# Filler matmuls added on the tensor engine between the router-logit matmuls

A Trainium2 kernel in raw Bass, reviewed for correctness before it was run.

## The reference

~~~python
import math
import jax, jax.numpy as jnp
from jax import lax
import numpy as np
D_MODEL = 1024
BATCH = 1
SEQ = 256
DEPTH = 2
N_A_LAYERS = DEPTH // 2
N_B_LAYERS = DEPTH - N_A_LAYERS
N_DENSE_LAYERS = (DEPTH + 1) // 2
N_MOE_LAYERS = DEPTH // 2
N_META = 16
RG_BLOCK_WIDTH = 128
D_RNN = (4 * D_MODEL // 3) // RG_BLOCK_WIDTH * RG_BLOCK_WIDTH
N_RG_BLOCKS = D_RNN // RG_BLOCK_WIDTH
CONV_WIDTH = 4
RG_C = 8.0
N_HEADS = D_MODEL // 64
QK_NOPE = 64
QK_ROPE = 32
V_HEAD = 64
KV_LORA = D_MODEL // 4
Q_LORA = 3 * D_MODEL // 8
ROPE_THETA = 10000.0
Q_BLOCK = 128
D_FF = 3 * D_MODEL
N_EXPERTS = 8
TOP_K = 2
E_FF = 7 * D_MODEL // 2
RMS_EPS = 1e-6
kernel_name = "yoco_rglru_mla_moe_hybrid"
def rms_norm(x, gain):
    xf = x.astype(jnp.float32)
    y = xf * lax.rsqrt(jnp.mean(xf * xf, axis=-1, keepdims=True) + RMS_EPS) * gain.astype(jnp.float32)
    return y.astype(x.dtype)
def rope_tables(t_len):
    pos = jnp.arange(t_len, dtype=jnp.float32)
    inv = ROPE_THETA ** (-jnp.arange(0, QK_ROPE, 2, dtype=jnp.float32) / QK_ROPE)
    ang = pos[:, None] * inv[None, :]
    return jnp.cos(ang), jnp.sin(ang)
def apply_rope(x, cos, sin):
    xf = x.astype(jnp.float32)
    x1, x2 = jnp.split(xf, 2, axis=-1)
    out = jnp.concatenate([x1 * cos - x2 * sin, x2 * cos + x1 * sin], axis=-1)
    return out.astype(x.dtype)
def _lru_combine(e1, e2):
    a1, b1 = e1
    a2, b2 = e2
    return a1 * a2, a2 * b1 + b2
def rglru_block(u, w_in, conv_w, conv_b, ga_w, ga_b, gx_w, gx_b, lam, w_out):
    b, t, _ = u.shape
    y, xr = jnp.split(u @ w_in, 2, axis=-1)
    xp = jnp.pad(xr, ((0, 0), (CONV_WIDTH - 1, 0), (0, 0)))
    xc = conv_b + sum(xp[:, k:k + t] * conv_w[k] for k in range(CONV_WIDTH))
    xb = xc.reshape(b, t, N_RG_BLOCKS, RG_BLOCK_WIDTH)
    r = jax.nn.sigmoid(jnp.einsum('btnc,ncd->btnd', xb, ga_w).reshape(b, t, D_RNN) + ga_b)
    ig = jax.nn.sigmoid(jnp.einsum('btnc,ncd->btnd', xb, gx_w).reshape(b, t, D_RNN) + gx_b)
    log_a = -RG_C * r.astype(jnp.float32) * jax.nn.softplus(-lam.astype(jnp.float32))
    a = jnp.exp(log_a)
    bx = jnp.sqrt(-jnp.expm1(2.0 * log_a)) * (ig * xc).astype(jnp.float32)
    _, hs = lax.associative_scan(_lru_combine, (a, bx), axis=1)
    return (jax.nn.gelu(y) * hs.astype(u.dtype)) @ w_out
def shared_latent_kv(h, kv_norm, w_dkv, latent_norm, w_ukv, cos, sin):
    b, t, _ = h.shape
    u = rms_norm(h, kv_norm)
    ckv, k_rope = jnp.split(u @ w_dkv, [KV_LORA], axis=-1)
    ckv = rms_norm(ckv, latent_norm)
    kv = (ckv @ w_ukv).reshape(b, t, N_HEADS, QK_NOPE + V_HEAD)
    k_nope, v = jnp.split(kv, [QK_NOPE], axis=-1)
    k_rope = apply_rope(k_rope, cos, sin)
    return k_nope, k_rope, v
def mla_block(u, k_nope, k_rope, v, w_dq, q_norm, w_uq, w_o, cos, sin):
    b, t, _ = u.shape
    cq = rms_norm(u @ w_dq, q_norm)
    q = (cq @ w_uq).reshape(b, t, N_HEADS, QK_NOPE + QK_ROPE)
    q_nope, q_rope = jnp.split(q, [QK_NOPE], axis=-1)
    q_rope = apply_rope(q_rope, cos[:, None, :], sin[:, None, :])
    n_blk = -(-t // Q_BLOCK)
    pad = n_blk * Q_BLOCK - t
    padt = lambda z: jnp.pad(z, [(0, 0), (0, pad)] + [(0, 0)] * (z.ndim - 2))
    q_nope, q_rope, kn, kr, vv = padt(q_nope), padt(q_rope), padt(k_nope), padt(k_rope), padt(v)
    scale = (QK_NOPE + QK_ROPE) ** -0.5
    neg = jnp.finfo(jnp.float32).min
    outs = []
    for blk in range(n_blk):
        s0, e = blk * Q_BLOCK, (blk + 1) * Q_BLOCK
        s = (jnp.einsum('bqhd,bkhd->bhqk', q_nope[:, s0:e], kn[:, :e])
             + jnp.einsum('bqhr,bkr->bhqk', q_rope[:, s0:e], kr[:, :e])).astype(jnp.float32) * scale
        mask = jnp.arange(s0, e)[:, None] >= jnp.arange(e)[None, :]
        p = jax.nn.softmax(jnp.where(mask, s, neg), axis=-1).astype(vv.dtype)
        outs.append(jnp.einsum('bhqk,bkhd->bqhd', p, vv[:, :e]))
    o = jnp.concatenate(outs, axis=1)[:, :t].reshape(b, t, N_HEADS * V_HEAD)
    return o @ w_o
def swiglu(u, w_gate_up, w_down):
    g, up = jnp.split(u @ w_gate_up, 2, axis=-1)
    return (jax.nn.silu(g) * up) @ w_down
def moe_swiglu(u, router_w, router_b, w_gate_up, w_down):
    b, t, d = u.shape
    tok = u.reshape(b * t, d)
    logits = (tok @ router_w).astype(jnp.float32) + router_b.astype(jnp.float32)
    probs = jax.nn.softmax(logits, axis=-1)
    top_p, top_i = lax.top_k(probs, TOP_K)
    top_p = top_p / jnp.sum(top_p, axis=-1, keepdims=True)
    gate = jnp.sum(jax.nn.one_hot(top_i, N_EXPERTS, dtype=jnp.float32) * top_p[..., None], axis=1)
    y = jnp.zeros_like(tok)
    for ex in range(N_EXPERTS):
        y = y + gate[:, ex:ex + 1].astype(tok.dtype) * swiglu(tok, w_gate_up[ex], w_down[ex])
    return y.reshape(b, t, d)
def setup_inputs(seed: int = 0) -> dict:
    key = jax.random.key(seed)
    ks = iter(jax.random.split(key, 48))
    nrm = lambda shape, fan_in: jax.random.normal(next(ks), shape, jnp.float32) * (fan_in ** -0.5)
    gain = lambda shape: 1.0 + 0.02 * jax.random.normal(next(ks), shape, jnp.float32)
    small = lambda shape, s=0.02: s * jax.random.normal(next(ks), shape, jnp.float32)
    na, nb, nd, nm = N_A_LAYERS, N_B_LAYERS, N_DENSE_LAYERS, N_MOE_LAYERS
    a_c = jax.random.uniform(next(ks), (na, D_RNN), jnp.float32, 0.9, 0.999)
    a_base = a_c ** (1.0 / RG_C)
    lam = jnp.log(a_base) - jnp.log1p(-a_base)
    return {
        "x": jax.random.normal(next(ks), (BATCH, SEQ, D_MODEL), jnp.float32),
        "meta_tokens": jax.random.normal(next(ks), (N_META, D_MODEL), jnp.float32),
        "a_pre_norm": gain((na, D_MODEL)),
        "a_w_in": nrm((na, D_MODEL, 2 * D_RNN), D_MODEL),
        "a_conv_w": nrm((na, CONV_WIDTH, D_RNN), CONV_WIDTH),
        "a_conv_b": small((na, D_RNN)),
        "a_gate_a_w": nrm((na, N_RG_BLOCKS, RG_BLOCK_WIDTH, RG_BLOCK_WIDTH), RG_BLOCK_WIDTH),
        "a_gate_a_b": small((na, D_RNN)),
        "a_gate_x_w": nrm((na, N_RG_BLOCKS, RG_BLOCK_WIDTH, RG_BLOCK_WIDTH), RG_BLOCK_WIDTH),
        "a_gate_x_b": small((na, D_RNN)),
        "a_lambda": lam,
        "a_w_out": nrm((na, D_RNN, D_MODEL), D_RNN),
        "a_post_norm": gain((na, D_MODEL)),
        "kv_norm": gain((D_MODEL,)),
        "kv_w_dkv": nrm((D_MODEL, KV_LORA + QK_ROPE), D_MODEL),
        "kv_latent_norm": gain((KV_LORA,)),
        "kv_w_ukv": nrm((KV_LORA, N_HEADS * (QK_NOPE + V_HEAD)), KV_LORA),
        "b_pre_norm": gain((nb, D_MODEL)),
        "b_w_dq": nrm((nb, D_MODEL, Q_LORA), D_MODEL),
        "b_q_norm": gain((nb, Q_LORA)),
        "b_w_uq": nrm((nb, Q_LORA, N_HEADS * (QK_NOPE + QK_ROPE)), Q_LORA),
        "b_w_o": nrm((nb, N_HEADS * V_HEAD, D_MODEL), N_HEADS * V_HEAD),
        "b_post_norm": gain((nb, D_MODEL)),
        "f_pre_norm": gain((nd, D_MODEL)),
        "f_w_gate_up": nrm((nd, D_MODEL, 2 * D_FF), D_MODEL),
        "f_w_down": nrm((nd, D_FF, D_MODEL), D_FF),
        "f_post_norm": gain((nd, D_MODEL)),
        "m_pre_norm": gain((nm, D_MODEL)),
        "m_router_w": nrm((nm, D_MODEL, N_EXPERTS), D_MODEL),
        "m_router_b": small((nm, N_EXPERTS), 0.01),
        "m_w_gate_up": nrm((nm, N_EXPERTS, D_MODEL, 2 * E_FF), D_MODEL),
        "m_w_down": nrm((nm, N_EXPERTS, E_FF, D_MODEL), E_FF),
        "m_post_norm": gain((nm, D_MODEL)),
    }
def reference(x, meta_tokens,
              a_pre_norm, a_w_in, a_conv_w, a_conv_b, a_gate_a_w, a_gate_a_b, a_gate_x_w, a_gate_x_b,
              a_lambda, a_w_out, a_post_norm,
              kv_norm, kv_w_dkv, kv_latent_norm, kv_w_ukv,
              b_pre_norm, b_w_dq, b_q_norm, b_w_uq, b_w_o, b_post_norm,
              f_pre_norm, f_w_gate_up, f_w_down, f_post_norm,
              m_pre_norm, m_router_w, m_router_b, m_w_gate_up, m_w_down, m_post_norm):
    b = x.shape[0]
    h = jnp.concatenate([jnp.broadcast_to(meta_tokens.astype(x.dtype)[None], (b, N_META, x.shape[2])), x], axis=1)
    t = h.shape[1]
    cos, sin = rope_tables(t)
    k_nope = k_rope = v = None
    for layer in range(DEPTH):
        if layer < N_A_LAYERS:
            i = layer
            mix = rglru_block(rms_norm(h, a_pre_norm[i]), a_w_in[i], a_conv_w[i], a_conv_b[i],
                              a_gate_a_w[i], a_gate_a_b[i], a_gate_x_w[i], a_gate_x_b[i],
                              a_lambda[i], a_w_out[i])
            h = h + rms_norm(mix, a_post_norm[i])
        else:
            if layer == N_A_LAYERS:
                k_nope, k_rope, v = shared_latent_kv(h, kv_norm, kv_w_dkv, kv_latent_norm, kv_w_ukv, cos, sin)
            i = layer - N_A_LAYERS
            mix = mla_block(rms_norm(h, b_pre_norm[i]), k_nope, k_rope, v,
                            b_w_dq[i], b_q_norm[i], b_w_uq[i], b_w_o[i], cos, sin)
            h = h + rms_norm(mix, b_post_norm[i])
        j = layer // 2
        if layer % 2 == 0:
            ff = swiglu(rms_norm(h, f_pre_norm[j]), f_w_gate_up[j], f_w_down[j])
            h = h + rms_norm(ff, f_post_norm[j])
        else:
            ff = moe_swiglu(rms_norm(h, m_pre_norm[j]), m_router_w[j], m_router_b[j], m_w_gate_up[j], m_w_down[j])
            h = h + rms_norm(ff, m_post_norm[j])
    return h[:, N_META:]
_drawn_inputs = setup_inputs
def setup_inputs(seed=0):
    import zlib
    import numpy as np
    out = dict(_drawn_inputs(seed))
    spreads = {}
    factors = {'a_gate_a_b': 4.531, 'b_q_norm': 8.0, 'm_post_norm': 6.145}
    for name, (base, spread) in spreads.items():
        noise = np.random.default_rng([zlib.crc32(name.encode()), seed]).standard_normal(out[name].shape)
        drawn = base * np.exp(spread * noise) if base else spread * noise
        out[name] = __import__('jax').numpy.asarray(drawn.astype(out[name].dtype))
    for name, factor in factors.items():
        out[name] = (out[name] * factor).astype(out[name].dtype)
    return out
~~~

## The kernel before

This version passed the check below.

Parts that the change does not touch are left out, as marked.

~~~python
from contextlib import ExitStack
import numpy as np
import concourse.bass as bass
from concourse import mybir
ALU = mybir.AluOpType
ACT = mybir.ActivationFunctionType
F32 = mybir.dt.float32
F32R = mybir.dt.float32r
I32 = mybir.dt.int32
AX_X = mybir.AxisListType.X
P = 128
D = 1024
KD = D // P
META, SEQ = 16, 256
T = META + SEQ
XB = [(0, 128), (128, 128), (256, 16)]
TB = [(META, 128), (META + 128, 128)]
NB = len(TB)
KB = [(0, META)] + TB
KX = META + P + META + P
SW = 448
ALL, REAL = slice(0, T), slice(META, T)
RNN = 1280
RB = RNN // P
HB = RB // 2
CONV = 4
HEADS, NOPE, ROPE, VD = 16, 64, 32, 64
QK = NOPE + ROPE
LORA, QLORA = 256, 384
KL, KQ = LORA // P, QLORA // P
FF = 3072
KF = FF // P
NE, TOPK = 8, 2
EF = 3584
NT = 512
KE = EF // P
GROUP = 32
BIG, SMALL = 0, 1
CAPS = (96, 64)
NGS = tuple(cap // GROUP for cap in CAPS)
PAIRS = NE // 2
CAP = CAPS[BIG]
ROUNDS = -(-SEQ // CAP)
EPS = 1e-6
CHUNK = 2048
FIRST_PIECE = 13
RAW, SPLIT = 6, 3
LAG = 3
BANKS = 6
PARAM = {}
# ... lines 51 to 56 left out
NPARAM = _n
CONST = {}
_n = 0
for _name, _w in (("ident", P), ("ones", P), ("tri", P), ("iota", P), ("valid", NB), ("expert", 3 * NE),
                  ("mask0", META + 128), ("mask1", T), ("cos", T), ("sin", T)):
    CONST[_name] = (_n, _n + _w)
    _n += _w
NCONST = _n
# ... lines 65 to 78 left out
PLAN = chunk_plan()
CH = {(name, j): n for n, (name, j, _) in enumerate(PLAN)}
NC0 = len(PLAN)
PAIRED = CH[("dqr", 0)]
def landings(n):
    return n // RAW + 1 + (n >= PAIRED and n % RAW == PAIRED % RAW)
TURNED_IN = ((6, 7, 5), (0, 1, 2))
BACK = ((2, 5), (6, 7))
SECTIONS = ((0, 512), (2048, 384))
PLACE = [{(n, g): divmod(ng * n + g, 4) for n in range(4) for g in range(ng)} for ng in NGS]
# ... lines 89 to 94 left out
EPLAN = expert_chunks()
EC = len(EPLAN)
RING, RING_RAW, RING_OWN = 17 * CHUNK, 6 * CHUNK, 5 * CHUNK
RING_ENDS = (RING_RAW, RING_RAW + RING_OWN, RING)
WORDS = [4 * SECTIONS[u][1] if kind != "down" else CHUNK for kind, u, _ in EPLAN]
# ... lines 100 to 109 left out
OFFSETS = ring_offsets()
LANDINGS = EC // 2
GATE_END, UP_END = (7, 23), (15, 31)
DOWN = 4 * KD
# ... lines 114 to 120 left out
TURNED = ((), (0, 1, 2), (3, 4, 5), (6, 7))
QUERIES = [[] for _ in range(HEADS)]
# ... lines 123 to 125 left out
OLD_ROWS = {HEADS - 3: [(0, 0), (0, 1)], HEADS - 2: [(1, 0), (1, 1)]}
# ... lines 127 to 153 left out
TILES = tile_plan()
TN = {(name, j): n for n, (name, j, _) in enumerate(TILES)}
EMPTIED = [sum(x[2] == TILES[n][2] for x in TILES[:n + 1]) for n in range(len(TILES))]
NORMS = [("a", KD), ("ao", KD), ("f", KD), ("fo", KD), ("b", KD), ("ckv", KL), ("cq", KQ)]
NORM = {name: i for i, (name, _) in enumerate(NORMS)}
PARTS = [("a", KD), ("f", KD), ("kv", KD), ("b", KD), ("ckv", KL), ("cq", KQ), ("o", KD)]
PART = {name: sum(k for _, k in PARTS[:i]) for i, (name, _) in enumerate(PARTS)}
NORMED = {name: n - PART["ckv"] for name, n in PART.items()}
WIDE = {"cq": REAL}
DECAYS = [(0, 0, 3), (0, 3, 5), (1, 5, 8), (1, 8, RB)]
GELUS = [(0, 4), (4, 6), (6, 8), (8, RB)]
ADDED = {name: (i + 1) * (KD - 2) for i, name in enumerate(("ao", "f", "fo", "b"))}
RES = {"ao": 0, "fo": KD}
SQ = {"f": 0, "b": KD, "m": 2 * KD}
# ... lines 168 to 192 left out
def yoco_kernel(nc, w, params, consts, gain_rows, x_tok, out):
    with ExitStack() as ctx:
        def sb(name, shape, dt=F32, stack=None):
            return (stack or ctx).enter_context(nc.sbuf_tensor(name, shape, dt))
        def sem(name):
            return ctx.enter_context(nc.semaphore(name))
        par = sb("par", [P, NPARAM])
        con = sb("con", [P, NCONST])
        small = sb("small", [P, 256])
        gw = sb("gw", [P, KD, NE])
# ... lines 203 to 205 left out
        banks = [ctx.enter_context(nc.psum_tensor(f"bank{i}", [P, 512], F32)) for i in range(8)]
# ... lines 207 to 209 left out
        def cn(name):
            a, b = CONST[name]
            return con[:, a:b]
        ident, ones, eps = cn("ident"), cn("ones"), pr("eps")
        body = ExitStack()
        raw, w_hi, w_lo = [None] * RAW, [None] * SPLIT, [None] * SPLIT
# ... lines 216 to 268 left out
        SC = [(0, META, META + P), (META + P + 16, 0, KX)]
# ... lines 270 to 297 left out
        gain_row = nc.dram_tensor("gain_row", (1, D), F32, kind="Internal").ap()
# ... lines 299 to 356 left out
        FIRST = PLAN[0][2] // 2
# ... lines 358 to 394 left out
        CASTS = {8: (0, 0), 9: (0, 1), 11: (1, 0), 12: (1, 1), 14: (2, 0), 15: (2, 1)}
        LOWS = {10: (0, 0), 11: (0, 1), 13: (1, 0), 14: (1, 1), 16: (2, 0), 17: (2, 1)}
        NEW_ROWS = [(TN[("b_out", (3, 1))] + 1 + i) % BANKS for i in range(2 * NB)]
        step = {}
        EH_PAIR, EH_BEFORE = 2 * sum(NGS), (0, 2 * NGS[BIG])
        EA_PAIR, EA_BEFORE = 2 * (sum(NGS) - 2), (0, 2 * (NGS[BIG] - 1))
        block = ctx.enter_context(nc.Block())
        @block.tensor
        def _(pe):
# ... lines 404 to 440 left out
            def sum_added(name, at=ALL):
                pe.wait_ge(sq_added, ADDED[name])
                nc.tensor.matmul(banks[6 + NORM[name] % 2][:, at], ones, sq[:, 0, at], start=True, stop=False)
            def sum_taken(name):
                sum_added(name)
# ... lines 446 to 451 left out
            def turn_tokens(name, src, c):
                ps = bank_of(name, c)
                for b, (t0, n) in enumerate(XB):
                    last = nc.tensor.transpose(ps[:, t0:t0 + n], src[0:n, b, c * P:(c + 1) * P], ident[0:n, 0:n])
                mark(last, ("tile", TN[(name, c)]))
            pe.wait_ge(warm_zeroed, 1)
            pe.wait_ge(in_x[0], 16)
            for _ in range(7):
                nc.tensor.matmul(banks[7][:, 0:256], warm[:, 0:P], warm[:, P:], start=True, stop=True)
            pe.wait_ge(in_ident, 16)
            for b in range(3):
# ... lines 463 to 470 left out
            def gates(half):
                wa, wx = chunk("ga", half), chunk("gx", half)
                for m in range(half * HB, half * HB + HB):
                    pe.wait_ge(xc_lo_done, m + 1)
                    for name, wc, key in (("r", wa, "ga"), ("i", wx, "gx")):
                        ps = bank_of(name, m)
                        last = product(ps[:, 0:T], [x[:, m % HB, :] for x in wc], (xc_hi[:, m, :], xc_lo[:, m, :]), True, True)
                        mark(last, ("tile", TN[(name, m)]),
                             *([("chunk", CH[(key, half)])] if m % HB == HB - 1 else []))
            def first_two_tiles():
                ps = [bank_of("xr", m) for m in range(2)]
                wc = split_views(0, w_hi), split_views(0, w_lo)
                pe.wait_ge(first_lo, 1)
                for k in range(KD):
                    if k == KD // 2:
                        pe.wait_ge(lo_done, 1)
                    pe.wait_ge(act_lo, PART["a"] + k + 1)
                    for m in range(2):
                        last = product(ps[m][:, ALL], [x[:, k, P * m:P * m + P] for x in wc], [x[:, k, :] for x in u],
                                       k == 0, k == KD - 1)
                        if k == KD - 1:
                            mark(last, ("tile", TN[("xr", m)]), *([("chunk", 0)] if m else []))
            for j in range(4):
                if j == 0:
                    first_two_tiles()
                else:
                    two_tiles("xr", j)
                for c in TURNED[j]:
                    turn_tokens("hT", x_in, c)
            gates(0)
            two_tiles("xr", 4)
            two_tiles("y", 0)
            gates(1)
            for j in range(1, RB // 2):
                wc = chunk("y", j)
                for m in (2 * j, 2 * j + 1):
                    columns_tile("y", m, wc, P * (m % 2), u, KD, P, *([("chunk", CH[("y", j)])] if m % 2 else []))
            def keep_busy(n, bank=6):
                for _ in range(n):
                    nc.tensor.matmul(banks[bank][:, :], ident, con[:, 0:NT], start=True, stop=True)
            pe.wait_ge(in_const, 16)
            for m in range(KD):
                columns_tile("a_out", m, chunk("a_out", m), 0, (xc_hi, xc_lo), RB, P, ("chunk", CH[("a_out", m)]),
                             ready=None if m else z_lo)
            sum_added("ao")
            sum_emptied("ao", "a_out", KD - 1, sq[:, KD - 1, :])
            keep_busy(4)
            def blocks_outside(tiles):
                ps = [bank_of(name, m) for name, m, _, _, _, _, _, _ in tiles]
                for k in range(KD):
                    for o, (name, m, wc, c0, act, at, ready, keys) in zip(ps, tiles):
                        pe.wait_ge(act_lo, ready(k))
                        last = product(o[:, at], [x[:, k, c0:c0 + P] for x in wc], [x[:, k, at] for x in act],
                                       k == 0, k == KD - 1)
                        if k == KD - 1:
                            mark(last, ("tile", TN[(name, m)]), *keys)
            wg, wu = chunk("f_gate", 0), chunk("f_up", 0)
            blocks_outside([(name, m, wc, P * m, u, ALL, lambda k: PART["f"] + k + 1,
                             [("chunk", CH[(key, 0)])] if m else [])
                            for name, key, wc in (("f_g", "f_gate", wg), ("f_u", "f_up", wu)) for m in range(2)])
            sum_taken("f")
            for j in range(1, KF // 2):
                for name, key in (("f_g", "f_gate"), ("f_u", "f_up")):
                    wc = chunk(key, j)
                    for m in (2 * j, 2 * j + 1):
                        columns_tile(name, m, wc, P * (m % 2), u, KD, P, *([("chunk", CH[(key, j)])] if m % 2 else []))
            for q in range(KD // 2):
                ps = [bank_of("f_down", 2 * q + i) for i in range(2)]
                for r in range(3):
                    wc = chunk("f_down", 3 * q + r)
                    if q == 0:
                        pe.wait_ge(flo_done, KD * (r + 1))
                    for i in range(2):
                        for k in range(KD):
                            f = KD * r + k
                            last = product(ps[i][:, 0:T], [x[:, k, P * i:P * i + P] for x in wc],
                                           (hid_hi[:, f, :], hid_lo[:, f, :]), f == 0, f == KF - 1)
                        if r == 2:
                            mark(last, ("tile", TN[("f_down", 2 * q + i)]),
                                 *([("chunk", CH[("f_down", 3 * q + r)])] if i else []))
                    if r < 2:
                        mark(last, ("chunk", CH[("f_down", 3 * q + r)]))
            sum_added("fo")
            sum_emptied("fo", "f_down", KD - 1, sq[:, KD - 1, :])
            keep_busy(4)
            ub = (ub_hi, ub_lo)
            wk, wq = chunk("dkv", 0), chunk("dq", 0)
            blocks_outside([("ckv", m, wk, P * m, u, ALL, lambda k: PART["kv"] + 2 * k + 1,
                             [("chunk", CH[("dkv", 0)])] if m else []) for m in range(KL)] +
                           [("cq", m, wq, P * m, ub, REAL, lambda k: PART["kv"] + 2 * k + 2,
                             [("chunk", CH[("dq", 0)])] if m else []) for m in range(2)])
            sum_taken("b")
            (q_hi, r_hi), (q_lo, r_lo) = chunk("dqr", 0)
            columns_tile("cq", 2, (q_hi, q_lo), 0, ub, KD, P, at=REAL)
            columns_tile("krope", 0, (r_hi, r_lo), 0, u, KD, QK, ("chunk", CH[("dqr", 0)]))
            for k in range(KL):
                pe.wait_ge(latent_sq, k + 1)
                sum_block("ckv", sq[:, k, :], k)
            for k in range(KQ):
                pe.wait_ge(latent_sq, KL + k + 1)
                sum_block("cq", sq[:, KL + k, REAL], k)
            pe.wait_ge(act_lo, PART["ckv"] + KL)
            for half in range(2):
                wc = chunk("ukv", half)
                for m in range(4 * half, 4 * half + 4):
                    columns_tile("kn", m, wc, P * (m % 4), (ckv_hi, ckv_lo), KL, at=slice(0, KX))
                for b, (t0, n) in enumerate(KB):
                    ps = bank_of("v", (b, half))
                    for k in range(KL):
                        last = product(ps[:, :], [x[:, k, t0:t0 + P] for x in (ckv_hi, ckv_lo)],
                                       [x[:, k, 512:1024] for x in wc], k == 0, k == KL - 1)
                    mark(last, ("tile", TN[("v", (b, half))]), *([("chunk", CH[("ukv", half)])] if b == 2 else []))
            def scores(h):
                ps = bank_of("s", h)
                for b in range(NB):
                    c, k0, kn = SC[b]
                    last = nc.tensor.matmul(ps[:, c:c + kn], qT[h // 4 % 2][:, h % 4, P * b:P * b + P], kT[:, h, k0:k0 + kn],
                                            start=True, stop=True)
                mark(last, ("tile", TN[("s", h)]))
            def turn_probs(h):
                pe.wait_ge(prob_done, h + 1)
                ps = bank_of("pt", h)
                p = s_sb[:, h % 4, :]
                for i, c in enumerate((0, SC[1][0] + META, SC[1][0] + META + P + META, P)):
                    last = nc.tensor.transpose(ps[:, P * i:P * i + P], p[:, c:c + P], ident)
                mark(last, ("tile", TN[("pt", h)]))
            def weigh_pair(h):
                ps = banks[6 + h // 2 % 2]
                if h >= 4:
                    pe.wait_ge(act_lo, PART["o"] + h // 2 - 1)
                pe.wait_ge(emptied["A"], EMPTIED[TN[("pt", h + 1)]])
                two = [(ps[VD * i:VD * i + VD, :], pT[:, (h + i) % 4, :], slice(VD * (h + i), VD * (h + i) + VD)) for i in range(2)]
                for o, p, c in two:
                    nc.tensor.matmul(o[:, 0:2 * P], v_tok[:, 0, c], p[:, 0:2 * P], start=True, stop=False)
                for o, p, c in two:
                    nc.tensor.matmul(o[:, P:2 * P], v_tok[:, 1, c], p[:, 2 * P:3 * P], start=False, stop=False)
                for b in range(NB):
                    for o, p, c in two:
                        last = nc.tensor.matmul(o[:, P * b:P * b + P], v_meta[:, b, c], p[:, 3 * P:4 * P], start=False,
                                                stop=(b == 1))
                mark(last, ("weighed", h), ("weighed", h + 1))
            pe.wait_ge(act_lo, PART["cq"] + KQ)
            def queries(g, parts=(0, 1, 2, 3)):
                wc = chunk("uq", g)
                for i in parts:
                    name, m = (("qn", 2 * g), ("qn", 2 * g + 1), ("qro", g), ("qsw", g))[i]
                    columns_tile(name, m, wc, P * i, (cq_hi, cq_lo), KQ, P, *([("chunk", CH[("uq", g)])] if i == 3 else []),
                                 at=REAL)
            queries(0)
            queries(1, (0, 1))
            for h in range(HEADS):
                g = h // 4
                if h % 4 == 0:
                    pe.wait_ge(emptied["A"], EMPTIED[TN[("qn", 2 * g + 1)]])
                    pe.wait_ge(qrope_done, g + 1)
                    pe.wait_ge(krope_copied, 3)
                scores(h)
                for group, part in QUERIES[h]:
                    queries(group, (part,))
                if h >= LAG:
                    turn_probs(h - LAG)
                if h >= LAG + 3 and (h - LAG) % 2 == 1:
                    weigh_pair(h - LAG - 3)
            def turn_old(b, half):
                ps = bank_of("h_old", (b, half))
                t0, n = TB[b]
                for i in range(4):
                    last = nc.tensor.transpose(ps[:, P * i:P * i + P], hT[:, 4 * half + i, t0:t0 + n], ident)
                mark(last, ("tile", TN[("h_old", (b, half))]))
            for h in range(HEADS - LAG, HEADS):
                turn_probs(h)
                for b, half in OLD_ROWS.get(h, ()):
                    turn_old(b, half)
                if (h - HEADS) % 2 == 1:
                    weigh_pair(h - 3)
            weigh_pair(HEADS - 2)
            for j in range(4):
                wc = chunk("b_out", j)
                for b, (t0, n) in enumerate(TB):
                    ps = bank_of("b_out", (j, b))
                    for k in range(KD):
                        if j == 0 and b == 0:
                            pe.wait_ge(act_lo, PART["o"] + k + 1)
                        last = product(ps[:, 0:256], [x[:, k, t0:t0 + n] for x in u], [x[:, k, :] for x in wc],
                                       k == 0, k == KD - 1)
                    mark(last, ("tile", TN[("b_out", (j, b))]), *([("chunk", CH[("b_out", j)])] if b else []))
            pe.wait_ge(gw_done, 1)
            for b in range(NB):
                for half in range(2):
                    pe.wait_ge(h_new, 2 * b + half + 1)
                    ps = banks[NEW_ROWS[2 * b + half]]
                    for i in range(4):
                        c = NT * half + P * i
                        last = nc.tensor.transpose(ps[:, P * i:P * i + P], h_tok[:, b, c:c + P], ident)
                    mark(last, ("h_new", b, half))
            zeros = cn("mask1")[:, 0:NB * NE]
            nc.tensor.matmul(banks[6][:, 0:NB * NE], ones, zeros, start=True, stop=False)
            for b, (t0, n) in enumerate(TB):
                for k in range(KD):
                    pe.wait_ge(*((hT_by_dve if k >= 4 else hT_by_act), b + 1))
                    nc.tensor.matmul(banks[6][:, NE * b:NE * b + NE], hT[:, k, t0:t0 + n], gw[:, k, :],
                                     start=False, stop=False)
            last = nc.tensor.matmul(banks[6][:, 0:NB * NE], ones, zeros, start=False, stop=True)
            mark(last, "logits")
            keep_busy(2, 4)
            pe.wait_ge(assigned, 1)
            a = rt[:, 0, :]
            nc.tensor.matmul(banks[7][:, 0:NB * NE], cn("tri"), a, start=True, stop=False)
            mark(nc.tensor.matmul(banks[7][:, NE:NB * NE], ones, a[:, 0:NE], start=False, stop=True), "positions")
            nc.tensor.matmul(banks[6][:, 0:NE], ones, a[:, 0:NE], start=True, stop=False)
            mark(nc.tensor.matmul(banks[6][:, 0:NE], ones, a[:, NE:NB * NE], start=False, stop=True), "totals")
            pe.wait_ge(u_done, 2 * NB)
            pe.wait_ge(sel_done, 1)
            for k in range(KD):
                for b in range(NB):
                    last = nc.tensor.matmul(banks[4 + k // 4][:, CAP * (k % 4):CAP * (k % 4) + CAP],
                                            u_tok[:, b, P * k:P * k + P], sel[:, b, :], start=(b == 0), stop=(b == NB - 1))
                if k % 4 == 3:
                    mark(last, ("first_x", k // 4))
            pe.wait_ge(rounds_ready, 1)
            rounds = pe.value_load(rounds_i[0:1, 0:1], min_val=1, max_val=ROUNDS)
            base = step["loop"] = count[0]
            def expert(it, kind):
                ex, ng, place = 2 * it + kind, NGS[kind], PLACE[kind]
                def emark(ins, *keys):
                    mark(ins, *(("e", kind) + key for key in keys))
                def landed_chunk(c):
                    pe.wait_ge(ring_landed[c % LANDINGS], ex * 32 + 16 * (c // LANDINGS + 1))
                    return ring_piece(kind, c)
                def strip(q, t, width):
                    return banks[q][GROUP * t:GROUP * t + GROUP, 0:width]
                def group(g):
                    return slice(GROUP * g, GROUP * g + GROUP)
                def turn(u, q):
                    pe.wait_ge(eh_done, it * EH_PAIR + EH_BEFORE[kind] + ng * u + q + 1)
                    if u == 0 and q == 0:
                        pe.wait_ge(y_left, ex + 1)
                        pe.wait_ge(y_right, ex * 3 + 3)
                        if kind == SMALL:
                            pe.wait_ge(scatter_added, it * 4 + 8)
                    parts = SECTIONS[u][1] // P
                    for i in range(parts):
                        last = nc.tensor.transpose(banks[TURNED_IN[u][q]][:, P * i:P * i + P],
                                                   e_h[:, q, bass.ds(i, P, step=parts)], ident)
                    emark(last, ("turned", u, q))
                def turn_gated():
                    pe.wait_ge(gated_done, ex + 1)
                    if kind == SMALL:
                        pe.wait_ge(scatter_added, it * 4 + 8)
                    for b in range(NB):
                        last = nc.tensor.transpose(banks[5][0:CAP, P * b:P * b + P], gated_sel[:, b, :], ident)
                    emark(last, ("gated",))
                def gather_x(half):
                    pe.wait_ge(sel_done, ex + 2)
                    for f in range(4):
                        c = NT * half + P * f
                        for b in range(NB):
                            last = nc.tensor.matmul(banks[3 + half][:, CAP * f:CAP * f + CAP], u_tok[:, b, c:c + P],
                                                    sel[:, b, :], start=(b == 0), stop=(b == NB - 1))
                    emark(last, ("x", half))
                def scatter():
                    pe.wait_ge(y_left, ex + 1)
                    pe.wait_ge(y_right, ex * 3 + 3)
                    pe.wait_ge(selT_done, ex + 2)
                    for n in range(2):
                        for b in range(NB):
                            ps = banks[BACK[n][b]]
                            nc.tensor.matmul(ps[:, :], selT[BIG][0:CAP, b, :], y_big[0:CAP, NT * n:NT * n + NT],
                                             start=True, stop=False)
                            last = nc.tensor.matmul(ps[:, :], selT[SMALL][0:CAP, b, :], y_small[0:CAP, NT * n:NT * n + NT],
                                                    start=False, stop=True)
                            emark(last, ("scattered", NB * n + b))
                def weigh(q, t, block, g, n, w, start, stop):
                    u, tile, i = block
                    bank, at = place[(tile, g)]
                    return nc.tensor.matmul(strip(q, t, NT), eT[u][:, bank, P * i + GROUP * at:P * i + GROUP * at + GROUP],
                                            w[:, n, :], start=start, stop=stop)
                for c, (kind_of, u, part) in enumerate(EPLAN):
                    w = landed_chunk(c)
                    if kind_of != "down":
                        if c == 0:
                            pe.wait_ge(x_by_act, ex * 4 + 4)
                            if kind == BIG:
                                pe.wait_ge(scatter_added, it * 4 + 4)
                        if c == 4:
                            pe.wait_ge(x_by_dve, ex * 4 + 4)
                        if c == GATE_END[1] - 7:
                            pe.wait_ge(silu_done, it * EH_PAIR + EH_BEFORE[kind] + ng)
                        if c == UP_END[0] - 7 and kind == BIG:
                            pe.wait_ge(selT_done, ex + 2)
                        if c == UP_END[1] - 7 and kind == BIG:
                            pe.wait_ge(eT_by_act, it * EA_PAIR + EA_BEFORE[kind] + ng - 1)
                        if c == UP_END[1] - 7:
                            pe.wait_ge(eh_done, it * EH_PAIR + EH_BEFORE[kind] + ng)
                        width = SECTIONS[u][1]
                        for n in range(4):
                            for g in range(ng):
                                q, t = place[(n, g)]
                                last = nc.tensor.matmul(strip(q + 3 * (kind_of == "up"), t, width), x_T[:, part, group(g)],
                                                        w[:, width * n:width * n + width],
                                                        start=(part == 0), stop=(part == KD - 1))
                    else:
                        d = c - DOWN
                        if d in (0, 8):
                            pe.wait_ge(eT_by_act, it * EA_PAIR + EA_BEFORE[kind] + (ng - 1) * (1 + d // 8))
                            pe.wait_ge(eT_by_dve, ex * 2 + 1 + d // 8)
                        rows2 = w.rearrange("p (r n c) -> p r n c", r=2, n=2)
                        start, stop = d == 0, c == EC - 1
                        in_six = ((0, 0), (1, 0), (2, 0), (0, 1)) if kind == BIG else ((0, 0), (1, 0), (0, 1), (1, 1))
                        for r, block in enumerate(part):
                            for t, (g, n) in enumerate(in_six):
                                last = weigh(6, t, (u, *block), g, n, rows2[:, r], start and r == 0, stop and r == 1)
                        if kind == BIG:
                            for r, block in enumerate(part):
                                for g in (1, 2):
                                    last = weigh(7, 2 * r + g - 1, (u, *block), g, 1, rows2[:, r], start, stop)
                    emark(last, ("chunk", c))
                    if c == 3 and kind == SMALL:
                        scatter()
                    if c == GATE_END[1] - 6:
                        for q in range(ng):
                            turn(0, q)
                    if c == DOWN + 1:
                        for q in range(ng):
                            turn(1, q)
                        for half in range(2):
                            gather_x(half)
                        turn_gated()
            with pe.Fori(0, rounds) as r:
                with nc.Fori(0, PAIRS, engines=(mybir.EngineType.PE,), hint_back_edge=True) as e:
                    it = r * PAIRS + e
                    expert(it, BIG)
                    expert(it, SMALL)
            step["per_pair"] = count[0] - base
            last_ex = rounds * NE
            pe.wait_ge(selT_done, last_ex + 2)
            for n in range(2):
                if n == 0:
                    pe.wait_ge(y_left, last_ex + 1)
                else:
                    pe.wait_ge(y_right, last_ex * 3 + 3)
                for b in range(NB):
                    mark(nc.tensor.matmul(banks[2 * n + b][:, :], selT[SMALL][0:CAP, b, :],
                                          y_small[0:CAP, NT * n:NT * n + NT],
                                          start=True, stop=True), ("last_scattered", 2 * n + b))
        def at(eng, *key):
            eng.wait_ge(pe_done, step[key if len(key) > 1 else key[0]])
        def at_tile(eng, name, j):
            at(eng, "tile", TN[(name, j)])
            return banks[TN[(name, j)] % BANKS]
        def at_expert(eng, it, kind, *key):
            eng.wait_ge(pe_done, it * step["per_pair"] + step[("e", kind) + key])
        def at_final(eng, rounds, *key):
            eng.wait_ge(pe_done, rounds * (PAIRS * step["per_pair"]) + (step[key if len(key) > 1 else key[0]] - step["per_pair"]))
        def slot_free(eng, n):
            if n >= SPLIT:
                at(eng, "chunk", n - SPLIT)
        @block.sync
        def _(sp):
            for b, (t0, n) in enumerate(XB):
                sp.dma_start(x_in[0:n, b, :], x_tok[t0:t0 + n, :]).then_inc(in_x[b], 16)
            sp.dma_start(par[:], params).then_inc(in_par, 16)
            sp.dma_start(con[:, 0:2 * P], consts[:, 0:2 * P]).then_inc(in_ident, 16)
            for n, (name, j, cols) in enumerate(PLAN):
                if n == RAW:
                    sp.dma_start(con[:, 2 * P:], consts[:, 2 * P:]).then_inc(in_const, 16)
                if n >= RAW:
                    sp.wait_ge(lo_done, n - RAW + 1)
                src = source(name, j)
                if name == "dqr":
                    rope = raw[n % RAW][:, KD * P:cols].rearrange("p (k n) -> p k n", k=KD)
                    sp.dma_start(rope, w_dkv[:, :, LORA:LORA + ROPE]).then_inc(landed[n % RAW], 16)
                    cols = KD * P
                sp.dma_start(raw[n % RAW][:, 0:cols].rearrange("p (k n) -> p k n", k=src.shape[1]), src)\
                    .then_inc(landed[n % RAW], 16)
            def ring_free(it, kind, c, first):
                d = used_before(kind, c)
                if d >= 0:
                    at_expert(sp, it, d // EC, "chunk", d % EC)
                elif not first:
                    sp.wait_ge(pe_done, it * step["per_pair"] + (step[("e", (d + 2 * EC) // EC, "chunk", d % EC)] - step["per_pair"]))
                elif c < RAW:
                    sp.wait_ge(lo_done, NC0 - RAW + c + 1)
                elif c < RAW + RING_OWN // CHUNK:
                    at(sp, "weighed", HEADS - 1)
                else:
                    at(sp, "chunk", min(NC0 - SPLIT + (c - RAW - RING_OWN // CHUNK) // 2, NC0 - 1))
            def expert_loads(it, kind, e, first=False):
                up = w["m_w_gate_up"][0, bass.ds(e, 1)].rearrange("a (k p) n -> p (a k) n", p=P)
                down = w["m_w_down"][0, bass.ds(e, 1)]
                tiles = [down[:, n0:n0 + 4 * width].rearrange("a (n p i) c -> p (a n) i c", p=P, n=4)
                         for n0, width in SECTIONS]
                for c, (kind_of, u, part) in enumerate(EPLAN):
                    ring_free(it, kind, c, first)
                    n0, width = SECTIONS[u]
                    dst = ring_piece(kind, c)
                    if kind_of != "down":
                        col = n0 + (EF if kind_of == "up" else 0)
# ... lines 869 to 873 left out
                    sp.dma_start(dst, src).then_inc(ring_landed[c % LANDINGS], 16)
            expert_loads(0, BIG, 0, first=True)
            sp.wait_ge(order_ready, 1)
            for i in range(1, NE):
# ... lines 878 to 894 left out
        def _(pool):
# ... lines 896 to 921 left out
            pool.dma_start(gain_row.rearrange("o (k p) -> p (o k)", p=P), pr("b_post"),
                           allow_slow_non_contiguous=True).then_inc(gain_stored, 16)
            def add_squares(name, ready, at=ALL):
                for m in range(1, KD - 1):
# ... lines 926 to 1311 left out
        def _(dve):
# ... lines 1313 to 1743 left out
            def expert(it, kind):
                ex, ng = 2 * it + kind, NGS[kind]
                if kind == SMALL:
                    for i in range(2 * NB):
# ... lines 1748 to 1750 left out
                        nc.vector.tensor_tensor(y, banks[BACK[n][b]][:, :], y, ALU.add).then_inc(scatter_added, 1)
                select(gated_sel, kind, True, gated_done)
                select(sel, kind + 1, False, sel_done)
                if kind == SMALL:
# ... lines 1755 to 1819 left out
_WEIGHTS = ["a_w_in", "a_gate_a_w", "a_gate_x_w", "a_w_out", "kv_w_dkv", "kv_w_ukv", "b_w_dq", "b_w_uq", "b_w_o",
            "f_w_gate_up", "f_w_down", "m_w_gate_up", "m_w_down"]
_VECTORS = {"a_pre": "a_pre_norm", "conv_b": "a_conv_b", "ga_b": "a_gate_a_b", "gx_b": "a_gate_x_b",
# ... lines 1823 to 1825 left out
def shape_constants():
    c = np.zeros((P, NCONST), np.float32)
    def put(name, x):
        c[:, CONST[name][0]:CONST[name][1]] = x
    put("ident", np.eye(P))
    put("ones", 1.0)
    put("tri", np.arange(P)[:, None] < np.arange(P)[None, :])
    put("iota", np.arange(P)[None, :])
    put("valid", [[float(i < n) for _, n in TB] for i in range(P)])
    put("expert", np.tile(np.arange(NE) + NE, 3)[None, :])
# ... lines 1836 to 1843 left out
    put("cos", np.tile(cos, (P // half, 1)))
    put("sin", np.tile(np.concatenate([-sin, sin]), (P // ROPE, 1)))
    return c
def kernel(**inputs):
# ... lines 1848 to 1864 left out
    aps = {n: nc.dram_tensor(f"in_{n}", a.shape, F32, kind="ExternalInput").ap() for n, a in arrays.items()}
    out = nc.dram_tensor("out_0", (SEQ, D), F32, kind="ExternalOutput").ap()
# ... lines 1867 to 1870 left out
~~~

## The change

The router logits come from many very narrow matmuls (eight columns each) that wait on copies of the new hidden state, so the PE array is mostly idle there and its clock can drop. After every second logit matmul the change issues a 256-column identity matmul into a scratch bank to keep the array active. The results are never read. The bank is the one that `keep_busy(2, 4)` already uses right after the logits.

~~~diff
--- before.py
+++ after.py
@@ -669,8 +669,10 @@
                 for k in range(KD):
                     pe.wait_ge(*((hT_by_dve if k >= 4 else hT_by_act), b + 1))
                     nc.tensor.matmul(banks[6][:, NE * b:NE * b + NE], hT[:, k, t0:t0 + n], gw[:, k, :],
                                      start=False, stop=False)
+                    if k % 2:
+                        nc.tensor.matmul(banks[4][:, 0:256], ident, con[:, 0:256], start=True, stop=True)
             last = nc.tensor.matmul(banks[6][:, 0:NB * NE], ones, zeros, start=False, stop=True)
             mark(last, "logits")
             keep_busy(2, 4)
             pe.wait_ge(assigned, 1)
~~~

## The check

The check is the build for the chip, then a run in the instruction-level simulator with its race detector on. The run must end, and the outputs must be finite and agree with the reference within bounds. The ways it can end:

A. it passes
B. a data race: two accesses to the same memory (SBUF, PSUM or DRAM) that nothing orders, a PSUM bank conflict among them
C. a semaphore race: a wait that different increments can meet, or an increment or clear that is not ordered with a wait and can change what the wait sees
D. deadlock or hang: instructions wait on each other for ever, whether the build finds the cycle, the simulator stops, or the run times out
E. NaN or inf turns up in an output or on the way
F. wrong values: finite, but they differ from the reference by more than the check allows
G. a read of memory that was never written or still holds another tile's data, or an access out of bounds
H. the build refuses the kernel: no space, an operand or instruction that the hardware rules do not allow, or a check of the builder such as low-precision accumulation
I. the chip stops the program with an error

## The review, before the run

**Bank 4 at this point (least trusted).** The new line writes `banks[4][:, 0:256]` with no wait of its own. What bank 4 holds then follows from `NEW_ROWS = [(TN[("b_out", (3, 1))] + 1 + i) % BANKS for i in range(2 * NB)]`, with `BANKS = 6`. `tile_plan` is not shown, but the PE program lets its tiles be counted:

- `turn_tokens(name, src, c)` is parameterised. `hT` takes 8 tiles. The hidden lines before `gates` must also transpose the tokens that feed `u`, since `first_two_tiles` needs `u` before any `hT` turn. That makes 8 more, 16 in total.
- `xr` 10, `r` and `i` 20, `y` 10: running total 56.
- `a_out` 8, `f_g` and `f_u` 48, `f_down` 8: 120.
- `ckv` 2, `cq` 3, `krope` 1, `kn` 8, `v` 6: 140.
- `qn` 8, `qro` 4, `qsw` 4: 156.
- `s` and `pt` 32, `h_old` 4, `b_out` 8: 200.

The last `b_out` tile is therefore number 199, and `NEW_ROWS` is banks 2, 3, 4, 5. Index `2 * b + half` equal to 2 is block 1, half 0, so bank 4 holds the transposed new rows of the second token block, chunks 0 to 3.

**Who reads it and what orders the two.** The logit loop waits with `pe.wait_ge(*((hT_by_dve if k >= 4 else hT_by_act), b + 1))`. So ACT copies half 0 into `hT`, and its copy of bank 4 is reported by `hT_by_act` reaching 2.

The first filler comes at b=0, k=1, when PE has only seen `hT_by_act >= 1`. That covers bank 2 and says nothing of bank 4. The fillers at b=0, k=3, 5 and 7 add only `hT_by_dve >= 1`, which covers bank 3. All four fillers of trip b=0 may therefore overwrite bank 4 before or during ACT's read of it. Only in trip b=1 does the wait for 2 make the write safe.

The timing is also tight. PE turns block 1 half 0, then half 1, then issues one ones-by-zeros matmul and two 8-column matmuls before the filler. ACT is reading a 512-column bank in about that window.

The existing `keep_busy(2, 4)` is no precedent. It stands after both trips, when PE has waited for `hT_by_act` and `hT_by_dve` to reach 2. The Trainium skill's PSUM page says a PE write and an ScalarE read in one bank and quadrant at once is a collision, even on disjoint columns. Here the columns overlap too, so `hT` for block 1 could also receive identity and ones.

**The way this could be safe.** If the early transposes of the normalised tokens were not in `TILES`, the total would be 192 and `NEW_ROWS` would be banks 0 to 3. Bank 4 would then hold the drained `b_out` tile (3, 0), and the filler would be harmless. The `name` and `src` arguments of `turn_tokens` speak against this.

**Checked and found safe.**
- Accumulation in bank 6: the filler's `start=True` clears written-bits only in bank 4, so the open logit group keeps its partial sums.
- Filler operands: `ident` is columns 0:128 of `con` and `con[:, 0:256]` is ident plus ones. Both are loaded under `in_ident`, for which PE has waited, and neither is written again.
- Shapes and dtypes: a [128,128] by [128,256] fp32 product fits one bank, with the same form as `keep_busy`.
- Semaphores: the filler has no `mark`, so `count[0]`, `step` and every `pe_done` target are unchanged.
- Earlier `b_out` and `h_old` contents of bank 4: PE has waited `h_new >= 4` before the logits.
- Later use: `first_x` rewrites bank 4 with `start=True` on the same in-order engine.
- No loop encloses the change, so there are no trip counts to re-check.
- No new wait was added, so a deadlock cannot come from it.

Chances: A 14%, B 77%, C 1%, D 1%, E 1%, F 4%, G 1%, H 0.5%, I 0.5%.

Forecast: B.

## The result

The version failed with a data race.

~~~text
PsumBankConflict: PSUM bank conflict (core 0): Activation READ(bank4) and the earlier PE WRITE(bank4) both use PSUM bank 4, partitions 0-31, and nothing orders them: the earlier instruction is PE instruction #3347 and engine Activation is only synchronized with PE instructions through #3336. Two engines may not access one 2048-byte PSUM bank within the same 32-partition quadrant at the same time, reads included and whether or not their bytes overlap (here partitions 0-127 on PE and 0-127 on Activation): the bank is one single-ported RAM per partition and the hardware does not arbitrate. On trn2 the NEFF runs to completion and NRT reports TRAINIUM_NC_ERROR_TYPE_PSUM_COLLISION (NRT_EXEC_COMPLETED_WITH_ERR, code 1004), a colliding read can return corrupted data and a colliding Activation or DVE write is mostly dropped; measured for every pairing of a PE write, an Activation read or write and a DVE read or write in one block, clean across quadrants and across banks. Order the two with a semaphore wait, or put them on different banks. (neuron-cc's scheduler fences such pairs, in a pass concourse does not run; Tile serializes the accesses to each PSUM bank.)
Prior Instruction I-3848 :  PE Matmult out=[dt.float32@bank4_set:[[512, 128], [1, 256]]] in=[dt.float32@con_set:[[1498, 128], [1, 256]], dt.float32@con_set:[[1498, 128], [1, 128]]] start_tensor_calc=True stop_tensor_calc=True tile_size=(128, 128) tile_position=(0, 0) 
Current Instruction I-9253 : ACT TensorCopy wait:S[pe_done]>=225 out=[dt.float32@hT_set+144:[[2176, 128], [272, 4], [1, 128]]] in=[dt.float32@bank4_set:[[512, 128], [1, 512]]]  update:S[hT_by_act]++1
~~~

## The repair

A later version passed the same check. Against the failing version:

~~~diff
--- before.py
+++ after.py
@@ -665,19 +665,19 @@
                     mark(last, ("h_new", b, half))
             zeros = cn("mask1")[:, 0:NB * NE]
             nc.tensor.matmul(banks[6][:, 0:NB * NE], ones, zeros, start=True, stop=False)
             for b, (t0, n) in enumerate(TB):
                 for k in range(KD):
                     pe.wait_ge(*((hT_by_dve if k >= 4 else hT_by_act), b + 1))
                     nc.tensor.matmul(banks[6][:, NE * b:NE * b + NE], hT[:, k, t0:t0 + n], gw[:, k, :],
                                      start=False, stop=False)
                     if k % 2:
-                        nc.tensor.matmul(banks[4][:, 0:256], ident, con[:, 0:256], start=True, stop=True)
+                        nc.tensor.matmul(banks[7][:, 0:256], ident, con[:, 0:256], start=True, stop=True)
             last = nc.tensor.matmul(banks[6][:, 0:NB * NE], ones, zeros, start=False, stop=True)
             mark(last, "logits")
             keep_busy(2, 4)
             pe.wait_ge(assigned, 1)
             a = rt[:, 0, :]
             nc.tensor.matmul(banks[7][:, 0:NB * NE], cn("tri"), a, start=True, stop=False)
             mark(nc.tensor.matmul(banks[7][:, NE:NB * NE], ones, a[:, 0:NE], start=False, stop=True), "positions")
             nc.tensor.matmul(banks[6][:, 0:NE], ones, a[:, 0:NE], start=True, stop=False)
             mark(nc.tensor.matmul(banks[6][:, 0:NE], ones, a[:, NE:NB * NE], start=False, stop=True), "totals")
~~~

## Why

**The fault.** The added line writes PSUM bank 4 while that bank still holds data that ACT has to read:

`nc.tensor.matmul(banks[4][:, 0:256], ident, con[:, 0:256], start=True, stop=True)`

**What bank 4 holds.** Just before the logits, PE transposes the new hidden rows into `banks[NEW_ROWS[2 * b + half]]`. The tool's ACT instruction identifies the tile. Its output is `hT_set+144` with pattern `[[2176, 128], [272, 4], [1, 128]]`. A row of 2176 is 8 chunks of 272 columns. Offset 144 is chunk 0 at column `META + 128`, the start of the second token block, and the pattern takes four chunks. The reader is therefore the copy of block 1, half 0, out of bank 4. That agrees with `NEW_ROWS` being banks 2, 3, 4, 5.

**The order of events.**
1. PE transposes block 1 half 0 into bank 4 and marks it. ACT's copy waits for `pe_done` at 225, which fits that mark.
2. PE goes on to half 1, the ones-by-zeros matmul and logit trip b=0.
3. In that trip PE waits for `hT_by_act` or `hT_by_dve` to reach only `b + 1`, which is 1. The tool shows that the bank 4 copy itself increments `hT_by_act`. By the `b + 1` pattern it is the second copy, so a value of 1 does not cover it.
4. The filler then writes bank 4, ordered with the copy in neither direction.

The message says this with numbers: ACT is synchronized with PE through #3336, and the write is #3347. Suppose #3336 is the last transpose of block 1 half 0. If each wait counts as an instruction, then after it come one wait, four transposes, the zeros matmul, and a wait and a matmul for each of k=0 and k=1. The eleventh instruction is the filler at b=0, k=1. If waits are not counted, the eleventh is the filler at b=0, k=3. Which numbering the tool uses is not shown, but both lie in trip b=0.

**The repair.** One token changes: `banks[4]` becomes `banks[7]`. The filler leaves the bank that ACT is reading, and nothing is added to the synchronization. This is a cure, because the conflicting pair no longer shares a bank.

Bank 7 appears free there from the visible code. Its last earlier PE use is `weigh_pair(HEADS - 2)`, since `6 + 14 // 2 % 2` is 7. The first `b_out` tile then waits for `act_lo` up to `PART["o"] + KD`, which appears to cover the evacuation of every pair. The evacuating lines are left out, so that step rests on the passing run. The next use is the "positions" matmul, later on PE's own stream, with `start=True`.

Bank 6 would have been a wrong choice. It holds the open logit group, and a `start=True` there would clear that group's written-bits.

`keep_busy(2, 4)` stays on bank 4 in the repaired version. It follows trip b=1, where PE has waited for `hT_by_act` to reach 2.

**Not settled.** The run stopped at the conflict, so the values the faulty version would have produced are not shown.

## On a chip

Yes, it can do harm; how the two accesses fall in time on a chip was not measured. By the Trainium skill's page "PSUM — Partial Sum Buffer", a PE write and a ScalarE read in one bank and quadrant at the same time are not arbitrated: the run ends with a collision error and the read can return wrong data. The code adds a second harm without any overlap in time: if the filler lands before ACT's copy, columns 0 to 255 of bank 4 hold identity and ones, which the copy would put into `hT` and so into the router logits of block 1 (not run).

## The review in hindsight

The review forecast B and had the mechanism right. Two steps decided it. The first was counting tiles to 200, so that the last `b_out` tile is number 199 and `NEW_ROWS` is banks 2 to 5, although `tile_plan` is left out. The tool confirms the consequence: bank 4 is read into `hT_set+144`, block 1, chunks 0 to 3. The second was matching each filler with the wait before it. In trip b=0 PE has seen `hT_by_act` reach no more than 1, which "covers bank 2 and says nothing of bank 4".

It also saw that `keep_busy(2, 4)` is no precedent, because it stands after trip b=1; the repaired version keeps that line on bank 4 and passes. Its escape case, a total of 192 tiles, would have put `NEW_ROWS` on banks 0 to 3, and the tool's bank number excludes it. One small slip shows: the review counts the filler at k=3 among those that add `hT_by_dve >= 1`, but k=3 still waits on `hT_by_act`, since the DVE semaphore is used from k=4 on. The conclusion does not depend on it.

## What to carry to other kernels

A matmul whose result is never read is still a write to a PSUM bank. Before adding one, list what the bank holds at that point and which wait proves that its last reader has finished. A filler that is safe after a loop may be unsafe inside it, because the early trips have passed only the early semaphore values. Where another bank is idle, moving the filler there can remove the conflict; check that bank's last reader and next use in the same way, and do not choose a bank with an open accumulation group, whose written-bits a `start=True` would clear.
